# A change to a kernel

A Trainium2 kernel in Tile. Each change is traced through the code before it is run; then its result is given, and at the end why.

## The inputs

From the reference program:

~~~python
D_MODEL = 1024
BATCH = 1
SEQ = 2048
DEPTH = 1
D_MIX = D_MODEL
HEAD_DIM = 64
RWKV_WIDTH = D_MIX // 2
SB_WIDTH = D_MIX - RWKV_WIDTH
RWKV_HEADS = RWKV_WIDTH // HEAD_DIM
SB_HEADS = SB_WIDTH // HEAD_DIM
DECAY_LORA = 64
ICLR_LORA = 64
SHIFT_COLS = 3 * RWKV_WIDTH + DECAY_LORA + ICLR_LORA
RWKV_COLS = SHIFT_COLS + RWKV_WIDTH
SB_COLS = 4 * SB_WIDTH
IN_COLS = RWKV_COLS + SB_COLS
Q_BLOCK = 128
NORM_EPS = 1e-6
GN_EPS = 64e-5
kernel_name = "hymba_rwkv7_stickbreaking_adaln"
_drawn_inputs = setup_inputs
def setup_inputs(seed: int = 0) -> dict:
    key = jax.random.key(seed)
    ks = jax.random.split(key, 20)
    nrm = lambda k, shape, s: s * jax.random.normal(k, shape, jnp.float32)
    return {
        "x": nrm(ks[0], (BATCH, SEQ, D_MODEL), 1.0),
        "c": nrm(ks[1], (BATCH, D_MODEL), 1.0),
        "norm_g": 1.0 + nrm(ks[2], (DEPTH, D_MODEL), 0.05),
        "ada_w": nrm(ks[3], (DEPTH, D_MODEL, 3 * D_MODEL), 0.5 * D_MODEL ** -0.5),
        "ada_b": nrm(ks[4], (DEPTH, 3 * D_MODEL), 0.02),
        "w_in": nrm(ks[5], (DEPTH, D_MODEL, IN_COLS), D_MODEL ** -0.5),
        "w_out": nrm(ks[6], (DEPTH, D_MIX, D_MODEL), D_MIX ** -0.5),
        "tshift_mu": jax.random.uniform(ks[7], (DEPTH, SHIFT_COLS), jnp.float32),
        "decay_w0": jax.random.uniform(ks[8], (DEPTH, RWKV_WIDTH), jnp.float32, minval=-4.0, maxval=1.0),
        "decay_w2": nrm(ks[9], (DEPTH, DECAY_LORA, RWKV_WIDTH), 0.5 * DECAY_LORA ** -0.5),
        "iclr_a0": nrm(ks[10], (DEPTH, RWKV_WIDTH), 0.5),
        "iclr_a2": nrm(ks[11], (DEPTH, ICLR_LORA, RWKV_WIDTH), 0.5 * ICLR_LORA ** -0.5),
        "k_k": 0.85 + nrm(ks[12], (DEPTH, RWKV_WIDTH), 0.05),
        "k_a": 1.0 + nrm(ks[13], (DEPTH, RWKV_WIDTH), 0.05),
        "r_k": nrm(ks[14], (DEPTH, RWKV_HEADS, HEAD_DIM), 0.1),
        "rwkv_ln_w": 1.0 + nrm(ks[15], (DEPTH, RWKV_WIDTH), 0.05),
        "rwkv_ln_b": nrm(ks[16], (DEPTH, RWKV_WIDTH), 0.02),
        "sb_norm_g": 1.0 + nrm(ks[17], (DEPTH, SB_WIDTH), 0.05),
        "final_g": 1.0 + nrm(ks[18], (D_MODEL,), 0.05),
    }
def setup_inputs(seed=0):
    import zlib
    import numpy as np
    out = dict(_drawn_inputs(seed))
    spreads = {}
    factors = {'norm_g': 2.99,
     'ada_b': 3.179,
     'decay_w2': 5.08,
     'k_k': 64.0,
     'k_a': 5.847,
     'rwkv_ln_w': 33.825,
     'rwkv_ln_b': 64.0,
     'sb_norm_g': 34.506}
    for name, (base, spread) in spreads.items():
        noise = np.random.default_rng([zlib.crc32(name.encode()), seed]).standard_normal(out[name].shape)
        drawn = base * np.exp(spread * noise) if base else spread * noise
        out[name] = __import__('jax').numpy.asarray(drawn.astype(out[name].dtype))
    for name, factor in factors.items():
        out[name] = (out[name] * factor).astype(out[name].dtype)
    return out
~~~

## The kernel

This version passes the check below. Parts that the changes do not touch are left out, as marked.

~~~python
import math
from contextlib import ExitStack, nullcontext
import concourse.bass as bass
from concourse import mybir
from concourse.masks import make_identity
F32 = mybir.dt.float32
F32R = mybir.dt.float32r
F16 = mybir.dt.float16
BF16 = mybir.dt.bfloat16
I32 = mybir.dt.int32
AF = mybir.ActivationFunctionType
ALU = mybir.AluOpType
AX = mybir.AxisListType
PSUM = bass.MemoryType.PSUM
DRAM = bass.MemoryType.DRAM
P = 128
D = 1024
KB = D // P
TB = 512
NEG_E = -math.exp(-0.5)
def _bc(ap, shape):
    return ap.to_broadcast(shape)
def _side(*jobs):
    jobs = [[g, 0.0, float(t)] for g, t in jobs]
    while jobs:
        j = min(jobs, key=lambda x: x[1] / x[2])
        try:
            c = next(j[0])
        except StopIteration:
            jobs.remove(j)
            continue
        j[1] += c
        yield c
def _merge(*jobs):
    _run(_side(*jobs))
def _run(gen):
    for _ in gen:
        pass
def trunk(ctx, tc, a, out):
    nc = tc.nc
    PE, V, A, G, DMA = nc.tensor, nc.vector, nc.scalar, nc.gpsimd, nc.sync
    S = a["x"].shape[1]
    NB = S // TB
    x2, out2 = a["x"][0], out[0]
    w_in, ada_w, w_out = a["w_in"][0], a["ada_w"][0], a["w_out"][0]
    cp = ctx.enter_context(tc.tile_pool(name="const", bufs=1))
    sm = ctx.enter_context(tc.tile_pool(name="small", bufs=2))
    hp = ctx.enter_context(tc.tile_pool(name="hT", bufs=max(NB, 4)))
    wp = ctx.enter_context(tc.tile_pool(name="w", bufs=5))
    dp = ctx.enter_context(tc.tile_pool(name="dram", bufs=1, space=DRAM))
    pp = ctx.enter_context(tc.tile_pool(name="ps", bufs=2, space=PSUM))
    def mm_ps(name="mm"):
        return pp.tile([P, TB], F32, tag="mm", bufs=2, name=name)
    def z_ps(name="z"):
        return pp.tile([P, TB], F32, tag="z", bufs=3, name=name)
    def tr_ps(name="tr"):
        return pp.tile([P, TB], F32, tag="tr", bufs=2, name=name)
    def av_ps(name="av"):
        return pp.tile([P, TB], F32, tag="av", bufs=1, name=name)
    ident = cp.tile([P, P], F32, name="ident")
    make_identity(nc, ident)
    ones = cp.tile([P, P], F32, name="ones")
    G.memset(ones, 1.0)
    mhalf = cp.tile([P, 8], F32, name="mhalf")
    G.memset(mhalf, -0.5)
    id2 = cp.tile([P, 64], F32, name="id2")
    V.tensor_copy(out=id2[0:64], in_=ident[0:64, 0:64])
    V.tensor_copy(out=id2[64:128], in_=ident[64:128, 64:128])
    idb = cp.tile([P, P], BF16, name="idb")
    V.tensor_copy(out=idb, in_=ident)
    nmask = cp.tile([P, P], BF16, name="nmask")
    G.memset(nmask, -1e30)
    G.affine_select(out=nmask, in_=nmask, pattern=[[1, P]], compare_op=ALU.is_ge, fill=0.0, base=0,
                    channel_multiplier=-1)
    vecs = [("c", a["c"], 0, 8), ("ng", a["norm_g"], 0, 8), ("bsc", a["ada_b"], D, 8),
# ... lines 76 to 80 left out
    rows = cp.tile([P, P], F32, name="rows")
    col = {}
    r0 = 0
    for i, (nm, ap, off, n) in enumerate(vecs):
# ... lines 85 to 90 left out
    pv = cp.tile([P, nrow], F32, name="pv")
    V.tensor_copy(out=pv, in_=pv_ps[:, 0:nrow])
    def vec(nm, n=1, o=0):
        return pv[:, col[nm] + o:col[nm] + o + n]
    cact = cp.tile([P, 8], F32, name="cact")
    A.activation(out=cact, in_=vec("c", 8), func=AF.Sigmoid)
    V.tensor_tensor(out=cact, in0=cact, in1=vec("c", 8), op=ALU.mult)
    w0h = cp.tile([P, 4], F32, name="w0h")
    V.tensor_scalar(out=w0h, in0=vec("w0", 4), scalar1=0.5, scalar2=None, op0=ALU.mult)
    a0h = cp.tile([P, 4], F32, name="a0h")
    V.tensor_scalar(out=a0h, in0=vec("a0", 4), scalar1=0.5, scalar2=None, op0=ALU.mult)
    kah = cp.tile([P, 4], F32, name="kah")
    V.tensor_scalar(out=kah, in0=vec("ka", 4), scalar1=0.5, scalar2=None, op0=ALU.mult)
    kam = cp.tile([P, 4], F32, name="kam")
    V.tensor_scalar(out=kam, in0=vec("ka", 4), scalar1=-0.5, scalar2=1.0, op0=ALU.mult, op1=ALU.add)
    nkk = cp.tile([P, 4], F32, name="nkk")
    V.tensor_scalar(out=nkk, in0=vec("kk", 4), scalar1=-1.0, scalar2=None, op0=ALU.mult)
    mu1 = cp.tile([P, 13], F32, name="mu1")
    V.tensor_scalar(out=mu1, in0=vec("mu", 13), scalar1=-1.0, scalar2=1.0, op0=ALU.mult, op1=ALU.add)
    hth, htl = [], []
    xblk = {}
    def load_x(b):
        xs = []
        for i in range(4):
            xt = xp_.tile([P, D], F32, tag="xa", name="xt")
            DMA.dma_start(out=xt, in_=x2[b * TB + i * P:b * TB + (i + 1) * P])
            xs.append(xt)
        xblk[b] = xs
    sbk = ctx.enter_context(ExitStack())
    kp = sbk.enter_context(tc.tile_pool(name="kv", bufs=1))
    xctx = ExitStack()
    xp_ = xctx.enter_context(tc.tile_pool(name="xp", bufs=10))
    if True:
        macc = [xp_.tile([P, D], F32, tag="macc", bufs=3, name="macc") for _ in range(3)]
        def mod_row(e, k):
            ad = xp_.tile([P, D], F32, tag="xa", name="ad")
            (A if e == 1 and k % 2 else DMA).dma_start(out=ad, in_=ada_w[k * P:(k + 1) * P, e * D:(e + 1) * D])
            if k == 0:
                V.tensor_scalar(out=macc[e], in0=ad, scalar1=cact[:, 0:1], scalar2=None, op0=ALU.mult)
            else:
                V.scalar_tensor_tensor(out=macc[e], in0=ad, scalar=cact[:, k:k + 1], in1=macc[e],
                                       op0=ALU.mult, op1=ALU.add)
        mod = av_ps()
        for e in range(2):
            for k in range(KB):
                mod_row(e, k)
            if e == 0:
                load_x(0)
            for m in range(8):
                PE.matmul(mod[:, 8 * e + m:8 * e + m + 1], macc[e][:, m * P:(m + 1) * P], ones[:, 0:1],
                          start=True, stop=True)
        shift = cp.tile([P, 8], F32, name="shift")
        V.tensor_tensor(out=shift, in0=mod[:, 0:8], in1=vec("bsh", 8), op=ALU.add)
        gk = cp.tile([P, 8], F32, name="gk")
        V.tensor_tensor(out=gk, in0=mod[:, 8:16], in1=vec("bsc", 8), op=ALU.add)
        V.scalar_tensor_tensor(out=gk, in0=gk, scalar=1.0, in1=vec("ng", 8), op0=ALU.add, op1=ALU.mult)
        bnd = cp.tile([P, 8], F32, name="bnd")
        ash = cp.tile([P, 8], F32, name="ash")
# ... lines 149 to 152 left out
        hsc = cp.tile([P, 8], F32, name="hsc")
        V.tensor_scalar(out=hsc.bitcast(I32), in0=bnd.bitcast(I32), scalar1=0x7F800000, scalar2=None,
                        op0=ALU.bitwise_and)
        his = cp.tile([P, 8], F32, name="his")
        V.tensor_scalar(out=his, in0=hsc, scalar1=2.0 ** -14, scalar2=None, op0=ALU.mult)
        V.reciprocal(out=hsc, in_=his)
        gs = cp.tile([P, 8], F32, name="gs")
        V.tensor_tensor(out=gs, in0=gk, in1=hsc, op=ALU.mult)
        shs = cp.tile([P, 8], F32, name="shs")
        V.tensor_tensor(out=shs, in0=shift, in1=hsc, op=ALU.mult)
    hm = cp.tile([P, 2, 64], F32, name="hm")
# ... lines 164 to 166 left out
    hm2 = cp.tile([P, 2], F32, name="hm2")
    V.tensor_copy(out=hm2, in_=hm[:, :, 0])
    xmask = cp.tile([P, 1, 2, 64], F32, name="xmask")
    fmask = cp.tile([P, 1, 64], F32, name="fmask")
    pidx = xp_.tile([P, 64], I32, tag="pidx", bufs=1, name="pidx")
    cidx = xp_.tile([P, 64], I32, tag="cidx", bufs=1, name="cidx")
# ... lines 173 to 180 left out
    def make_h(b):
        xs = xblk[b]
        for xt in xs:
            st6 = sm.tile([P, 2, 6], F32, name="xst6")
            mv = sm.tile([P, 2], F32, name="xmv")
# ... lines 186 to 188 left out
            ss = sm.tile([P, 1], F32, name="ss")
# ... lines 190 to 192 left out
            rs = sm.tile([P, 1], F32, name="rs")
            G.tensor_tensor(out=rs, in0=ss, in1=mhalf[:, 0:1], op=ALU.pow)
            A.activation(out=xt, in_=xt, func=AF.Copy, scale=rs)
        hh = hp.tile([P, KB, TB], F16, tag="hth", name="hh")
        hl = hp.tile([P, KB, TB], F16, tag="htl", name="hl")
        for k in range(KB):
# ... lines 199 to 201 left out
            h32 = xp_.tile([P, TB], F32, tag="h32", bufs=3, name="h32")
# ... lines 203 to 208 left out
    W = {}
    SB0 = 2176
    WCOL = {"q": (SB0, None), "k": (SB0 + 512, None), "v": (SB0 + 1024, None), "g": (SB0 + 1536, None),
            "r": (1664, None), "z": (1536, 12), "rr": (0, 0), "rk": (512, 4), "rv": (1024, 8)}
    def w_load(kind, j, early=False):
        c0 = WCOL[kind][0] + j * P
        if early:
            raw = xp_.tile([P, D], F32, tag="xa", name="raw").rearrange("p (k c) -> p k c", k=KB)
        else:
            raw = wp.tile([P, KB, P], F32, tag="raw", bufs=1, name="raw")
        DMA.dma_start(out=raw, in_=w_in[:, c0:c0 + P].rearrange("(k p) c -> p k c", p=P))
        wm = sm.tile([P, KB], F32, name="wm")
        V.tensor_reduce(out=wm, in_=raw, axis=AX.X, op=ALU.max, apply_absolute_value=True)
        V.tensor_tensor(out=wm, in0=wm, in1=his, op=ALU.mult)
        m1 = sm.tile([P, 1], F32, name="m1")
        V.tensor_reduce(out=m1, in_=wm, axis=AX.X, op=ALU.max)
        W[kind, j] = (raw, m1)
    def w_split(kind, j):
        raw, m1 = W[kind, j]
        tp = mm_ps("wtp")
        PE.transpose(tp[0:1, 0:P], m1, ident)
        yield 0.1
        m0 = sm.tile([P, 1], F32, name="m0")
        V.tensor_reduce(out=m0[0:1], in_=tp[0:1, 0:P], axis=AX.X, op=ALU.max)
        tq = mm_ps("wtq")
        PE.matmul(tq[:, 0:1], ones[0:1, :], m0[0:1], start=True, stop=True)
        yield 0.1
        mx = sm.tile([P, 1], F32, name="mx")
        V.tensor_scalar(out=mx, in0=tq[:, 0:1], scalar1=1e-30, scalar2=None, op0=ALU.max)
        p2 = sm.tile([P, 1], F32, name="p2")
        V.tensor_scalar(out=p2.bitcast(I32), in0=mx.bitcast(I32), scalar1=0x7F800000, scalar2=None,
                        op0=ALU.bitwise_and)
        uns = sm.tile([P, 1], F32, tag="uns", bufs=8, name="uns")
        V.tensor_scalar(out=uns, in0=p2, scalar1=2.0 ** -14, scalar2=None, op0=ALU.mult)
        ws = sm.tile([P, 1], F32, name="ws")
        V.reciprocal(out=ws, in_=uns)
        rk = sm.tile([P, KB, 1], F32, name="rkw")
        V.tensor_scalar(out=rk[:, :, 0], in0=his, scalar1=ws, scalar2=None, op0=ALU.mult)
        G.tensor_tensor(out=raw, in0=raw, in1=_bc(rk, [P, KB, P]), op=ALU.mult)
        wh = wp.tile([P, KB, P], F16, tag="wh", name="wh")
        wl = wp.tile([P, KB, P], F16, tag="wl", name="wl")
        A.activation(out=wh, in_=raw, func=AF.Copy)
        V.tensor_tensor(out=wl, in0=raw, in1=wh, op=ALU.subtract)
        W[kind, j] = (wh, wl, uns)
        m = WCOL[kind][1]
        if m is not None:
            um = sm.tile([P, 1], F32, tag="um", bufs=8, name="um")
            u1 = sm.tile([P, 1], F32, tag="u1", bufs=8, name="u1")
            V.tensor_tensor(out=um, in0=uns, in1=vec("mu", 1, m + j), op=ALU.mult)
            V.tensor_tensor(out=u1, in0=uns, in1=mu1[:, m + j:m + j + 1], op=ALU.mult)
            W[kind, j] += (um, u1)
    def w_prep(kind, j):
        w_load(kind, j, True)
        _run(w_split(kind, j))
    def inproj(w, b, name):
        wh, wl = w[0], w[1]
        ps = mm_ps(name)
        for k in range(KB):
            PE.matmul(ps, wh[:, k], hth[b][:, k], start=k == 0, stop=False)
            PE.matmul(ps, wh[:, k], htl[b][:, k], start=False, stop=False)
            PE.matmul(ps, wl[:, k], hth[b][:, k], start=False, stop=k == KB - 1)
            yield 0.65
        return ps
    def inproj_tok(w, b, name):
        wh, wl = w[0], w[1]
        ps = mm_ps(name)
        for i in range(4):
            t = slice(i * P, (i + 1) * P)
            for k in range(KB):
                PE.matmul(ps[:, t], hth[b][:, k, t], wh[:, k], start=k == 0, stop=False)
                PE.matmul(ps[:, t], hth[b][:, k, t], wl[:, k], start=False, stop=False)
                PE.matmul(ps[:, t], htl[b][:, k, t], wh[:, k], start=False, stop=k == KB - 1)
                if k % 4 == 3:
                    yield 0.65
        return ps
    ydram = [[dp.tile([P, TB], F32, name=f"y{m}_{b}") for b in range(NB)] for m in range(8)]
    zero1 = cp.tile([P, 1], F32, name="zero1")
    G.memset(zero1, 0.0)
    def shifted(pool, w, b, mrow, carry, dst):
        ps = yield from inproj(w, b, "pss")
        t2 = pool.tile([P, TB + 1], F32, tag="t2", bufs=2, name="t2")
        um, u1 = w[3], w[4]
        A.activation(out=t2[:, 1:TB + 1], in_=ps, func=AF.Copy, scale=um)
        V.tensor_copy(out=t2[:, 0:1], in_=carry)
        nxt = sm.tile([P, 1], F32, tag=f"carry{mrow}", bufs=2, name="nxt")
        V.tensor_copy(out=nxt, in_=t2[:, TB:TB + 1])
        V.scalar_tensor_tensor(out=dst, in0=ps, scalar=u1, in1=t2[:, 0:TB], op0=ALU.mult, op1=ALU.add)
        return nxt
    odram = dp.tile([S, TB], F32, name="odram")
    lzd = [dp.tile([P, TB], F32, name=f"lz{b}") for b in range(NB)]
    gdram = dp.tile([KB, P], F32, name="gdram")
    NST = 4 * NB
    kst, qst = {}, {}
    def proj_q(n):
        j, b = divmod(n, NB)
        wq = W["q", j]
        qt = kp.tile([P, 3, TB], F32R, tag="qt", bufs=2, name="qt")
        ps = yield from inproj(wq, b, "psq")
        A.activation(out=qt[:, 0], in_=ps, func=AF.Copy, scale=wq[2])
        V.scalar_tensor_tensor(out=qt[:, 2], in0=ps, scalar=wq[2], in1=qt[:, 0].bitcast(F32),
                               op0=ALU.mult, op1=ALU.subtract)
        DMA.dma_start(out=qt[64:128, 1].bitcast(F32), in_=qt[64:128, 0].bitcast(F32))
        DMA.dma_start(out=qt[0:64, 1].bitcast(F32), in_=qt[64:128, 0].bitcast(F32))
        DMA.dma_start(out=qt[64:128, 0].bitcast(F32), in_=qt[0:64, 0].bitcast(F32))
        qst[n] = qt
    def proj_k(n):
        j, b = divmod(n, NB)
        wk = W["k", j]
        kt = kp.tile([P, 2, TB], F32R, tag="kt", bufs=NB + 1, name="kt")
        ps = yield from inproj(wk, b, "psk")
        lo = kp.tile([P, TB], F32R, tag="klo", bufs=1, name="klo")
# ... lines 320 to 326 left out
    def proj_v(n):
        j, b = divmod(n, NB)
        wv = W["v", j]
        vt = kp.tile([P, 4, 2, 2, 64], F32R, tag="vt", bufs=NB + 1, name="vt")
        ps = (yield from inproj_tok(wv, b, "psv")).rearrange("p (t h d) -> p t h d", t=4, h=2)
        A.activation(out=vt[:, :, :, 0, :], in_=ps, func=AF.Copy, scale=wv[2])
        V.scalar_tensor_tensor(out=vt[:, :, :, 1, :], in0=ps, scalar=wv[2],
                               in1=vt[:, :, :, 0, :].bitcast(F32), op0=ALU.mult, op1=ALU.subtract)
        kst[n] = (kst[n], vt)
    def proj_g(kind, j, b, pool):
        wg = W[kind, j]
        ps = yield from inproj(wg, b, "psg")
        sg = pool.tile([P, TB], F32, tag="sg", bufs=2, name="sg")
        A.activation(out=sg, in_=ps, func=AF.Sigmoid, scale=wg[2])
        V.scalar_tensor_tensor(out=sg, in0=ps, scalar=wg[2], in1=sg, op0=ALU.mult, op1=ALU.mult)
        DMA.dma_start(out=ydram[j if kind == "r" else 4 + j][b], in_=sg)
    first = []
    def combine(j, b, pool):
        if pool is None:
            both = wp.tile([P, 2, TB], F32, tag="raw", bufs=1, name="both")
            ol, sg = both[:, 0].rearrange("p (q c) -> p q c", q=4), both[:, 1]
        else:
            ol = pool.tile([P, 4, P], F32, tag="ol", bufs=1, name="ol")
            sg = pool.tile([P, TB], F32, tag="sgl", bufs=1, name="sgl")
# ... lines 351 to 361 left out
    NS, NU, LEAD, LAG = 10, 7, 6, 1
    def attend(n_, sb):
        j, b = divmod(n_, NB)
        qt = qst[n_]
        otok = sb.tile([P, 4, 2, 64], F32, tag="otok", bufs=1, name="otok")
        groups = [(h, kb) for h in range(2) for kb in range(b, -1, -1)]
        att, carry, avs = {}, {}, {}
        def scores(i):
# ... lines 370 to 381 left out
            u = sb.tile([P, TB + 1], F32, tag="u", bufs=NU, name="u")
            s = sb.tile([P, TB], F32, tag="s", bufs=NS, name="s")
# ... lines 384 to 396 left out
        def turn(i):
            gi, ks = divmod(i, 4)
            q0 = ks if groups[gi][1] == b else 0
            tp = tr_ps()
            for q in range(q0, 4):
                PE.transpose(tp[:, q * P:(q + 1) * P], att[gi, q][:, ks * P:(ks + 1) * P], ident)
            r = slice(q0 * P, TB)
            ah = sb.tile([P, TB], F32R, tag="ah", bufs=LAG + 1, name="ah")
            al = sb.tile([P, TB], F32R, tag="al", bufs=LAG + 1, name="al")
            A.activation(out=ah[:, r], in_=tp[:, r], func=AF.Copy)
            V.tensor_tensor(out=al[:, r], in0=tp[:, r], in1=ah[:, r].bitcast(F32), op=ALU.subtract)
            return ah, al, r
        def weigh(i, ah, al, r):
            gi, ks = divmod(i, 4)
            h, kb = groups[gi]
            first, last = kb == b and ks == 0, kb == 0 and ks == 3
            if first:
                avs[h] = av_ps()
            av = avs[h]
            vs = kst[NB * j + kb][1][:, ks, h].rearrange("p l d -> p (l d)")
            PE.matmul(av[:, r], vs, ah[:, r], start=first, stop=False, skip_group_check=True)
            PE.matmul(av[:, r], vs, al[:, r], start=False, stop=last, skip_group_check=True)
            if last:
                ot = sb.tile([P, TB], F32, tag="ot", bufs=1, name="ot")
                A.activation(out=ot, in_=av, func=AF.Copy)
                tp = tr_ps("otp").rearrange("p (t x) -> p t x", t=4)
                for q in range(4):
                    PE.matmul(tp[:, q, 0:64], ot[:, q * P:(q + 1) * P], id2, start=True, stop=True)
                A.activation(out=otok[:, :, h, :], in_=tp[:, :, 0:64], func=AF.Copy)
        NI = 4 * len(groups)
# ... lines 427 to 430 left out
        for i in range(NI):
            if i + LEAD < NI:
                yield scores(i + LEAD)
            held.append((i, *turn(i)))
            yield 0.43
            if i >= LAG:
# ... lines 437 to 440 left out
        on = sb.tile([P, TB], F32, tag="ot", bufs=1, name="on").rearrange("p (t d) -> p t d", t=8)
        o8 = otok.rearrange("p t h d -> p (t h) d")
        G.tensor_tensor(out=on, in0=o8, in1=o8, op=ALU.mult)
        ssq = sm.tile([P, 8, 1], F32, name="ssq")
        V.tensor_reduce(out=ssq[:, :, 0], in_=on, axis=AX.X, op=ALU.add)
        V.tensor_scalar(out=ssq, in0=ssq, scalar1=1.0 / 64, scalar2=1e-6, op0=ALU.mult, op1=ALU.add)
        rsq = sm.tile([P, 8, 1], F32, name="rsq")
# ... lines 448 to 452 left out
    def gate_row():
        gr = xp_.tile([P, D], F32, tag="macc", bufs=3, name="gr")
        DMA.dma_start(out=gr[0:1], in_=a["ada_b"][:, 2 * D:3 * D])
        for k in range(KB):
            mod_row(2, k)
        for e in range(2):
            gps = mm_ps("gps")
            PE.matmul(gps[0:1], ones[:, 0:1], macc[2][:, e * TB:(e + 1) * TB], start=True, stop=True)
            V.tensor_tensor(out=gr[0:1, e * TB:(e + 1) * TB], in0=gps[0:1], in1=gr[0:1, e * TB:(e + 1) * TB],
                            op=ALU.add)
        DMA.dma_start(out=gdram.rearrange("(o k) c -> o (k c)", o=1), in_=gr[0:1])
    def proj_qkv(n):
        yield from proj_k(n)
        yield from proj_v(n)
        yield from proj_q(n)
    def make_hs(*bs):
        for b in bs:
            yield from make_h(b)
            if b + 2 < NB:
                load_x(b + 2)
    for kind in "kvq":
# ... lines 474 to 482 left out
    def proj_z(b, pool):
        z2 = pool.tile([P, TB], F32, tag="sg", bufs=2, name="z2")
        cz[0] = yield from shifted(pool, W["z", 0], b, "z", cz[0], z2)
        DMA.dma_start(out=lzd[b], in_=z2)
    def fill(n, sb):
        j, b = divmod(n, NB)
        j2, b2 = divmod(n + 2, NB)
        new = b == 2
        more = j2 < 4
        gk, gb = ("g", 2 * b) if b < 2 else ("r", 2 * b - 4)
        if b == 3 and j < 3:
            yield from w_split("g", j + 1)
        if new:
            yield from w_split("k" if more else "r", j2 if more else j)
            if more:
                w_load("v", j2)
            else:
                w_load("z", 0)
        if more:
            yield from proj_k(n + 2)
        if new and more:
            yield from w_split("v", j2)
            w_load("r", j)
        if more:
            yield from proj_v(n + 2)
        if new and more:
            yield from w_split("r", j)
            w_load("q", j2)
        if n == NST - 1:
            yield from w_split("rk", 0)
            w_load("rr", 0)
        yield from proj_g(gk, j, gb, sb)
        if n == NST - 2:
            yield from w_split("z", 0)
            w_load("rk", 0)
        if n == NST - 1:
            yield from w_split("rr", 0)
            w_load("rv", 0)
        yield from proj_g(gk, j, gb + 1, sb)
        if new and more:
            yield from w_split("q", j2)
            w_load("g", j2)
        if more:
            yield from proj_q(n + 2)
        if j > 0:
            yield from combine(j - 1, b, sb)
        if n == NST - 1:
            yield from w_split("rv", 0)
        if n >= NST - 2:
            for i in range(2):
                yield from proj_z(2 * (n - NST + 2) + i, sb)
        if b == 1:
            w_load("k" if j < 3 else "r", j + 1 if j < 3 else j)
    zeros = sm.tile([P, 64], F32, bufs=1, name="zeros")
    G.memset(zeros, 0.0)
    dts = []
    for i in range(2):
        e = dp.tile([2, 2, 8, 65, 64], F32, name=f"dt{i}")
        for m in range(2):
            for h in range(2):
                DMA.dma_start(out=e[m, h].rearrange("c s t -> s c t")[0:64],
                              in_=_bc(zeros[0:64].rearrange("p (o d) -> p o d", o=1), [64, 8, 64]))
        dts.append(e)
    with tc.tile_pool(name="sb", bufs=2) as sb:
        for n in range(NST):
            b = n % NB
            _merge((attend(n, sb), 2 * (3.4 + 5.2 * b) + 0.9), (fill(n, sb), 26.5 if n < NST - 2 else 21.5))
    sbk.close()
    HS = [slice(0, 64), slice(64, 128)]
    KS = [slice(64, 128), slice(0, 64)]
    SB, SK = [0, 1], [1, 0]
    rwk = ctx.enter_context(ExitStack())
    rc = rwk.enter_context(tc.tile_pool(name="rwc", bufs=1, reuse_waits="tile"))
    rst = rc.tile([P, TB], F32, name="rst")
    G.memset(rst, 1.0)
    G.memset(rst.rearrange("p (c t) -> p c t", t=64)[:, :, 0:1], 0.0)
    w2 = rc.tile([P, TB], F32, name="w2")
    DMA.dma_start(out=w2[0:64], in_=a["decay_w2"][0])
    DMA.dma_start(out=w2[64:128], in_=a["iclr_a2"][0])
    rw = rwk.enter_context(tc.tile_pool(name="rw", bufs=1, reuse_waits="tile"))
    rpk = ExitStack()
    rp_ = rpk.enter_context(tc.tile_pool(name="rp", bufs=1, reuse_waits="tile"))
    ep = rp_.tile([P, 8, 65], F32, name="ep")
    G.memset(ep[:, :, 0:1], 1.0)
    pr = rp_.tile([64, 2 * 256 + 80], F32, name="pr")
    G.memset(pr, 0.0)
    G.memset(pr[:, 256:512:17], 1.0)
    pb = rp_.tile([64, 256 + 80], F32, name="pb")
    G.memset(pb, 0.0)
    def view(t, o, *dims):
        return bass.AP(tensor=t.tensor, offset=t.offset + o, ap=[list(t.ap[0])] + [list(d) for d in dims])
    def invert():
        pt = rp_.tile([64, 512], F32, tag="pt", name="pt")
        yb = rp_.tile([64, 64], F32, tag="yb", name="yb")
        o = 256
        def mult(out, a, c):
            V.tensor_tensor(out=out, in0=a, in1=c, op=ALU.mult)
        def addup(out, a):
            V.tensor_reduce(out=out, in_=a, axis=AX.X, op=ALU.add)
# ... lines 582 to 605 left out
    for i in range(3):
        e = rw.tile([P, P], F32, name=f"sbd{i}")
        G.memset(e, 0.0)
        sbd.append(e)
    def cv8(ap):
        return ap.rearrange("p (c t) -> p c t", t=64)
    blk, car = {}, {}
    def rw_start(j):
        bork = rp_.tile([P, P], F32, tag="bork", bufs=2, name="bork")
        V.tensor_scalar(out=bork, in0=hm.rearrange("p h d -> p (h d)"), scalar1=vec("rk", 1, j),
                        scalar2=None, op0=ALU.mult)
        car[j] = [zero1, zero1, zero1, bork]
    def stage_p(n):
        j, b = divmod(n, NB)
        B = blk[n] = {}
# ... lines 621 to 623 left out
        lz = rp_.tile([P, TB], F32, tag="lz", name="lz")
        A.dma_start(out=lz, in_=lzd[b])
        rt = rp_.tile([P, TB], F32, tag="rt", name="rt")
        kt = rp_.tile([P, TB], F32, tag="kt", name="kt")
        vt = B["vt"] = rw.tile([P, TB], F32, tag="vt", bufs=2, name="vt")
        ar = B["ar"] = rw.tile([P, 8, 2, 64], F32, tag="ar", bufs=3, name="ar")
        bk = B["bk"] = rw.tile([P, 8, 2, 64], F32, tag="bk", name="bk")
        dc = B["dc"] = sm.tile([P, 8, 1], F32, tag="dc", bufs=4, name="dc")
        def shift_in(i, w, name, dst):
            cr[i] = yield from shifted(rp_, w, b, name, cr[i], dst)
        A.activation(out=lz[0:64], in_=lz[0:64], func=AF.Tanh)
        lw = rp_.tile([P, TB], F32, tag="lw", name="lw")
        th = rp_.tile([P, TB], F32, tag="th", name="th")
# ... lines 637 to 650 left out
        def keys():
            kn = rp_.tile([P, TB], F32, tag="kn", name="kn")
            A.activation(out=kn, in_=kt, func=AF.Copy, scale=nkk[:, j:j + 1])
            sq = rp_.tile([P, TB], F32, tag="tmp", name="sq")
            A.activation(out=sq, in_=kn, func=AF.Square)
            ks = rp_.tile([P, TB + 1], F32, tag="t2", bufs=2, name="ks")[:, 0:TB]
# ... lines 657 to 662 left out
            nt = rp_.tile([P, 8, 1], F32, name="nt")
            V.tensor_scalar(out=nt[:, :, 0], in0=pn[:, 0:8], scalar1=1e-24, scalar2=-2.0, op0=ALU.max, op1=ALU.mult)
            V.reciprocal(out=nt, in_=nt)
            nr = rp_.tile([P, TB], F32, tag="tmp", name="nr")
# ... lines 667 to 686 left out
        PE.matmul(pbo, cr[3], rt, start=True, stop=True)
        yield 0.85
        xv = rw.tile([P, TB], F32, tag="xv", name="xv")
        V.tensor_tensor(out=xv, in0=pbo, in1=vt, op=ALU.mult)
        B["xv"] = dp.tile([P, TB], F32, tag="xvd", bufs=4, name="xvd")
        DMA.dma_start(out=B["xv"], in_=xv)
    def stage_x(n):
        B = blk[n]
        ar, bk, dt = B["ar"], B["bk"], dts[n % 2]
        mn, ml = [], []
        for g in range(2):
            mn.append(rw.tile([P, 4, 2, 64], F32, tag="mn", bufs=4, name="mn"))
            ml.append(rw.tile([P, 4, 2, 64], F32, tag="ml", bufs=5, name="ml"))
# ... lines 700 to 709 left out
        def MN(ch):
            return mn[ch // 4][:, ch % 4]
        def ML(ch):
            return ml[ch // 4][:, ch % 4]
        B["MN"], B["ML"] = MN, ML
        dn = dp.tile([2, 8, 65, 64], F32, tag="dn", bufs=2, name="dn")
# ... lines 716 to 725 left out
        t16 = B["t16"] = rw.tile([P, 2, 8, 64], F32, tag="t16", name="t16")
# ... lines 727 to 729 left out
    def stage_t(n):
        B = blk[n]
        bk, vt, MN = B["bk"], B["vt"], B["MN"]
        tm = B["tm"] = rw.tile([P, 8, 2, 64], F32, tag="tm", bufs=2, name="tm")
# ... lines 734 to 739 left out
        zg = B["zg"] = rw.tile([P, 8, 2, 64], F32, tag="zg", bufs=2, name="zg")
# ... lines 741 to 753 left out
        bvs = B["bvs"] = rw.tile([P, 8, 64], F32, tag="bvs", bufs=2, name="bvs")
        A.activation(out=bvs, in_=bvp, func=AF.Copy)
    def stage_l(n):
        B = blk[n]
        MN, t16 = B["MN"], B["t16"]
        rf = B["rf"] = rw.tile([P, 8, 64], F32, tag="rf", bufs=2, name="rf")
# ... lines 760 to 765 left out
        ft = rw.tile([P, 8, 64], F32, tag="ft", name="ft")
        V.tensor_tensor(out=ft, in0=fp, in1=_bc(fmask, [P, 8, 64]), op=ALU.mult)
        cur = t16[:, 1]
        for i in range(3):
            xp = z_ps("xp").rearrange("p (c d) -> p c d", c=8)
# ... lines 771 to 775 left out
            nxt = rf if i != 1 else rw.tile([P, 8, 64], F32, tag="rh", name="rh")
# ... lines 777 to 779 left out
    def stage_c(n):
        j, b = divmod(n, NB)
        B = blk[n]
        ML, rf, ar, bvs, zg, dc, tm = (B[k] for k in ("ML", "rf", "ar", "bvs", "zg", "dc", "tm"))
        if b == 0:
            for h in range(2):
                G.memset(sbd[state[0] % 3][HS[h], h * 64:h * 64 + 64], 0.0)
        ysb = B["ysb"] = rw.tile([P, 4, 2, 64], F32, tag="ysb", name="ysb")
        for g in range(2):
            rp = tr_ps("rp").rearrange("p (c h d) -> p c h d", c=4, h=2)
            sp = av_ps("sp").rearrange("p (c e d) -> p c e d", c=4, e=2)
            for cc in range(4):
                ch = 4 * g + cc
                st, sn = sbd[state[0] % 3], sbd[(state[0] + 1) % 3]
                PE.matmul(rp[:, cc].rearrange("p h d -> p (h d)"), ar[:, ch].rearrange("p m t -> p (m t)"), st,
                          start=True, stop=False, skip_group_check=True)
                last = b == NB - 1 and ch == 7
                yield 1
                if not last:
                    sd = rw.tile([P, P], F32, tag="sd", bufs=2, name="sd")
                    A.activation(out=sd, in_=st, func=AF.Copy, scale=dc[:, ch])
                ws = rw.tile([P, 64], F32, tag="ws", bufs=2, name="ws")
                for h in range(2):
                    V.tensor_tensor(out=ws[HS[h]], in0=rp[0:64, cc, h], in1=bvs[HS[h], ch], op=ALU.add)
                for h in range(2):
                    PE.matmul(sp[HS[h], cc, 0], rf[HS[h], ch], ws[HS[h]], start=True, stop=True)
                yield 1
                for h in range(2):
                    A.activation(out=zg[HS[h], ch, h, :], in_=sp[HS[h], cc, 0], func=AF.Copy)
                for h in range(2):
                    if not last:
                        PE.matmul(sp[HS[h], cc, 1], tm[:, ch, h, :], zg[:, ch, h, :], start=True, stop=True)
                        V.scalar_tensor_tensor(out=sn[HS[h], h * 64:h * 64 + 64], in0=sp[HS[h], cc, 1],
                                               scalar=dc[HS[h], ch], in1=sd[HS[h], h * 64:h * 64 + 64],
                                               op0=ALU.mult, op1=ALU.add)
                for h in range(2):
                    PE.matmul(rp[64:128, cc, h], ML(ch)[:, h, :], zg[:, ch, h, :], start=False, stop=True,
                              skip_group_check=True)
                state[0] += 1
                yield 1
            for e in range(2):
                (A.activation if e else V.tensor_copy)(out=ysb[HS[e], 2 * g:2 * g + 2], in_=rp[64:128, e::2],
                                                       **({"func": AF.Copy} if e else {}))
    def stage_g(n):
        j, b = divmod(n, NB)
        B = blk.pop(n)
        ysb = B["ysb"]
        xv = rw.tile([P, TB], F32, tag="xv", name="xvr")
        DMA.dma_start(out=xv, in_=B["xv"])
        gv = rw.tile([P, TB], F32, tag="gv", name="gv")
        DMA.dma_start(out=gv, in_=ydram[j][b])
        st6 = sm.tile([P, 8, 6], F32, name="st6")
        mv = sm.tile([P, 8, 2], F32, name="mv")
        for q in range(8):
            V.bn_stats(out=st6[:, q], in_=ysb[:, q // 2, q % 2])
            V.bn_aggr(out=mv[:, q], in_=st6[:, q])
        vr = sm.tile([P, 8, 1], F32, name="vr")
        V.tensor_scalar(out=vr, in0=mv[:, :, 1:2], scalar1=64e-5, scalar2=None, op0=ALU.add)
        G.tensor_tensor(out=vr[:, :, 0], in0=vr[:, :, 0], in1=mhalf, op=ALU.pow)
        y8 = ysb.rearrange("p c h d -> p (c h) d")
        G.tensor_tensor(out=y8, in0=y8, in1=_bc(mv[:, :, 0:1], [P, 8, 64]), op=ALU.subtract)
        G.tensor_tensor(out=y8, in0=y8, in1=_bc(vr, [P, 8, 64]), op=ALU.mult)
        yield 1.5
        tp = z_ps("ytp")
        for i in range(4):
            PE.transpose(tp[:, i * P:(i + 1) * P], ysb[:, i].rearrange("p h d -> p (h d)"), ident)
        yield 0.44
        V.scalar_tensor_tensor(out=xv, in0=tp, scalar=vec("lnw", 1, j), in1=xv, op0=ALU.mult, op1=ALU.add)
        V.scalar_tensor_tensor(out=xv, in0=xv, scalar=vec("lnb", 1, j), in1=gv, op0=ALU.add, op1=ALU.mult)
        DMA.dma_start(out=ydram[j][b], in_=xv)
    def stage_pw(n):
        j, b = divmod(n, NB)
        if b == 0:
            rw_start(j)
        if j < 3 and 0 < b < 3:
            yield from w_split(("rk", "rr")[b - 1], j + 1)
        if j > 0 and b == 0:
            yield from w_split("rv", j)
        yield from stage_p(n)
        if j < 3 and b < 3:
            w_load(("rk", "rr", "rv")[b], j + 1)
    def stage_gtl(n):
        gn = stage_g(n - 1) if n > 0 else iter(())
        yield 1.0
        yield next(gn, 0)
        if n + 1 < NST:
            yield from stage_t(n + 1)
        yield from gn
        if n + 1 < NST:
            yield from stage_l(n + 1)
    def combines():
        for b in range(NB):
            yield from combine(3, b, None)
# ... lines 873 to 875 left out
    def load_wout(k2):
        wh = hp.tile([P, 2, D], F32R, tag="hth", name="woh")
        wl = hp.tile([P, 2, D], F32R, tag="htl", name="wol")
        for e in range(2):
            k = 2 * k2 + e
            raw = wp.tile([P, D], F32, tag="raw", bufs=1, name="wor")
# ... lines 882 to 889 left out
    def load_y(b, e):
        yt = []
        for m2 in range(4):
            t = op.tile([P, 2, 2 * P], F32, tag="yt", bufs=4, name="yt")
            for m in range(2):
                A.dma_start(out=t[:, m], in_=ydram[2 * m2 + m][b][:, 2 * e * P:2 * (e + 1) * P])
            yt.append(t)
        ys[b, e] = yt
    def split_y(b, i):
        hi, lo = [], []
        yt = ys[b, i // 2]
        for m4 in range(2):
            h = wp.tile([P, 4, P], F32R, tag="wh", name="yh")
            l = wp.tile([P, 4, P], F32R, tag="wl", name="yl")
# ... lines 904 to 911 left out
    def out_proj(b):
        if (b, 0) not in ys:
            load_y(b, 0)
        nxt = split_y(b, 0)
        load_y(b, 1)
        for i in range(4):
            yh, yl = nxt
            ro = slice(b * TB + i * P, b * TB + (i + 1) * P)
            xt = op.tile([P, D], F32, tag="xr", bufs=2, name="xr")
            DMA.dma_start(out=xt, in_=x2[ro])
            for n in range(2):
                ns = slice(n * TB, (n + 1) * TB)
                ps = mm_ps("po")
                for k in range(8):
                    wh, wl = woh[k // 2][:, k % 2, ns], wol[k // 2][:, k % 2, ns]
                    h, l = yh[k // 4][:, k % 4], yl[k // 4][:, k % 4]
                    PE.matmul(ps, h, wh, start=k == 0, stop=False)
                    PE.matmul(ps, h, wl, start=False, stop=False)
                    PE.matmul(ps, l, wh, start=False, stop=k == 7)
                    yield 0.65
                if n == 0 and i < 3:
                    nxt = split_y(b, i + 1)
                yg = op.tile([P, TB], F32, tag="yg", bufs=1, name="yg")
                V.tensor_tensor(out=yg, in0=ps, in1=gate[:, ns], op=ALU.mult)
                G.tensor_tensor(out=xt[:, ns], in0=xt[:, ns], in1=yg, op=ALU.add)
            junk = wp.tile([P, D], F32, tag="raw", bufs=1, name="junk")
            ss = sm.tile([P, 1], F32, name="ssf")
            A.activation(out=junk, in_=xt, func=AF.Square, accum_out=ss)
            V.tensor_scalar(out=ss, in0=ss, scalar1=1.0 / D, scalar2=1e-6, op0=ALU.mult, op1=ALU.add)
            rs = sm.tile([P, 1], F32, name="rsf")
            G.tensor_tensor(out=rs, in0=ss, in1=mhalf[:, 0:1], op=ALU.pow)
            V.scalar_tensor_tensor(out=xt, in0=xt, scalar=rs, in1=fg, op0=ALU.mult, op1=ALU.mult)
            DMA.dma_start(out=out2[ro], in_=xt)
    for n in range(NST):
        jobs = [(stage_c(n), 24), (stage_gtl(n), 9.4)]
        if n + 2 < NST:
            jobs.append((stage_pw(n + 2), 22.5))
        if n == NST - 2:
            _run(load_wout(3))
        if 0 <= n - (NST - 5) < 3:
            jobs.append((load_wout(n - (NST - 5)), 2))
        if n >= NST - 2:
            jobs.append((out_proj(n - NST + 2), 42))
        _merge(*jobs)
        if n + 3 == NST:
            rpk.close()
            op = rwk.enter_context(tc.tile_pool(name="op", bufs=1, reuse_waits="tile"))
            load_y(0, 0)
            gate = op.tile([P, D], F32, name="gate")
            A.dma_start(out=gate, in_=gdram.rearrange("(o k) c -> o (k c)", o=1).to_broadcast([P, D]))
            fg = op.tile([P, D], F32, name="fg")
            A.dma_start(out=fg, in_=a["final_g"].rearrange("(o d) -> o d", o=1).to_broadcast([P, D]))
    _merge((stage_g(NST - 1), 2), (out_proj(NB - 2), 42))
    _run(out_proj(NB - 1))
_INS = ["x", "c", "norm_g", "ada_w", "ada_b", "w_in", "w_out", "tshift_mu", "decay_w0", "decay_w2",
        "iclr_a0", "iclr_a2", "k_k", "k_a", "r_k", "rwkv_ln_w", "rwkv_ln_b", "sb_norm_g", "final_g"]
def kernel(**inputs):
    import numpy as np
    import concourse.bacc as bacc
    import concourse.tile as tile
    from concourse.bass_utils import run_bass_kernel_spmd
    nc = bacc.Bacc("TRN2", target_bir_lowering=False, num_devices=1)
    arrays, aps = {}, {}
    for name in _INS:
        arr = np.ascontiguousarray(inputs[name])
        arrays[f"in_{name}"] = arr
        aps[name] = nc.dram_tensor(f"in_{name}", arr.shape, mybir.dt.from_np(arr.dtype), kind="ExternalInput").ap()
    o = nc.dram_tensor("out_0", inputs["x"].shape, F32, kind="ExternalOutput").ap()
    with tile.TileContext(nc) as tc:
        with ExitStack() as ctx:
            trunk(ctx, tc, aps, o)
    r = run_bass_kernel_spmd(nc, [arrays], core_ids=[0])
    return r.results[0]["out_0"]
~~~

## The check

Each version is built for the chip and then run in the instruction-level simulator with its race detector on. The run must end, and the outputs must be finite and agree with the reference within bounds. A version can fail by a data race, a semaphore race, a deadlock, NaN or inf, wrong values, a read of memory that it has not written, or a refusal by the build. The simulator fills memory that was never written with NaN and refuses most reads of bytes that still belong to an earlier tile. Tile gives a tile its slot at its first write; tiles of one tag take their slots in the order in which the code first writes them, while other ready work may be reordered; a deadlock over slots is found when the kernel is built.

## Change 1, to the kernel above

~~~diff
--- before.py
+++ after.py
@@ -31,24 +31,55 @@
             continue
         j[1] += c
         yield c
+def _prio(tc, gen, off):
+    while True:
+        with tc.high_priority(off):
+            try:
+                c = next(gen)
+            except StopIteration:
+                return
+        yield c
 def _merge(*jobs):
     _run(_side(*jobs))
 def _run(gen):
     for _ in gen:
         pass
-def trunk(ctx, tc, a, out):
-    nc = tc.nc
+class _Slots:
+    def __init__(self, mem, used, bufs):
+        self.mem, self.used, self.bufs, self.rings = mem, used, bufs, {}
+    def tile(self, shape, dtype, name, tag=None, bufs=None):
+        tag = tag or name
+        n = self.bufs if bufs is None else bufs
+        ring = self.rings.setdefault(tag, [[], 0])
+        size = math.prod(shape[1:]) * (2 if dtype in (F16, BF16) else 4) // 4
+        if len(ring[0]) < n:
+            assert self.used[0] + size <= self.mem.shape[1]
+            ring[0].append(self.used[0])
+            self.used[0] += -(-size // 8) * 8
+        o = ring[0][ring[1] % n]
+        buf = self.mem[:, o:o + size]
+        ring[1] += 1
+        if dtype != F32:
+            buf = buf.bitcast(dtype)
+        dims = " ".join(f"d{i}" for i in range(1, len(shape)))
+        return buf.rearrange(f"p ({dims}) -> p {dims}", **{f"d{i}": shape[i] for i in range(2, len(shape))})
+def trunk(nc, a, out):
+    import concourse.tile as tile
+    ctx = ExitStack()
     PE, V, A, G, DMA = nc.tensor, nc.vector, nc.scalar, nc.gpsimd, nc.sync
     S = a["x"].shape[1]
     NB = S // TB
     x2, out2 = a["x"][0], out[0]
     w_in, ada_w, w_out = a["w_in"][0], a["ada_w"][0], a["w_out"][0]
-    cp = ctx.enter_context(tc.tile_pool(name="const", bufs=1))
-    sm = ctx.enter_context(tc.tile_pool(name="small", bufs=2))
-    hp = ctx.enter_context(tc.tile_pool(name="hT", bufs=max(NB, 4)))
-    wp = ctx.enter_context(tc.tile_pool(name="w", bufs=5))
-    dp = ctx.enter_context(tc.tile_pool(name="dram", bufs=1, space=DRAM))
-    pp = ctx.enter_context(tc.tile_pool(name="ps", bufs=2, space=PSUM))
+    mem = ctx.enter_context(nc.sbuf_tensor("kept", [P, 24320], F32))[:, :]
+    used = [0]
+    cp, hp, wp = (_Slots(mem, used, n) for n in (1, max(NB, 4), 5))
+    def dram(name, shape):
+        return nc.dram_tensor(name, shape, F32, kind="Internal").ap()
+    stage = ExitStack()
+    tc = stage.enter_context(tile.TileContext(nc, schedule_with_timeline_sim=True, name="attention"))
+    sm = stage.enter_context(tc.tile_pool(name="small", bufs=2))
+    pp = stage.enter_context(tc.tile_pool(name="ps", bufs=2, space=PSUM))
     def mm_ps(name="mm"):
         return pp.tile([P, TB], F32, tag="mm", bufs=2, name=name)
     def z_ps(name="z"):
@@ -116,7 +147,7 @@
             DMA.dma_start(out=xt, in_=x2[b * TB + i * P:b * TB + (i + 1) * P])
             xs.append(xt)
         xblk[b] = xs
-    sbk = ctx.enter_context(ExitStack())
+    sbk = stage.enter_context(ExitStack())
     kp = sbk.enter_context(tc.tile_pool(name="kv", bufs=1))
     xctx = ExitStack()
     xp_ = xctx.enter_context(tc.tile_pool(name="xp", bufs=10))
@@ -238,7 +269,7 @@
         p2 = sm.tile([P, 1], F32, name="p2")
         V.tensor_scalar(out=p2.bitcast(I32), in0=mx.bitcast(I32), scalar1=0x7F800000, scalar2=None,
                         op0=ALU.bitwise_and)
-        uns = sm.tile([P, 1], F32, tag="uns", bufs=8, name="uns")
+        uns = wp.tile([P, 1], F32, tag="uns", bufs=8, name="uns")
         V.tensor_scalar(out=uns, in0=p2, scalar1=2.0 ** -14, scalar2=None, op0=ALU.mult)
         ws = sm.tile([P, 1], F32, name="ws")
         V.reciprocal(out=ws, in_=uns)
@@ -252,8 +283,8 @@
         W[kind, j] = (wh, wl, uns)
         m = WCOL[kind][1]
         if m is not None:
-            um = sm.tile([P, 1], F32, tag="um", bufs=8, name="um")
-            u1 = sm.tile([P, 1], F32, tag="u1", bufs=8, name="u1")
+            um = wp.tile([P, 1], F32, tag="um", bufs=8, name="um")
+            u1 = wp.tile([P, 1], F32, tag="u1", bufs=8, name="u1")
             V.tensor_tensor(out=um, in0=uns, in1=vec("mu", 1, m + j), op=ALU.mult)
             V.tensor_tensor(out=u1, in0=uns, in1=mu1[:, m + j:m + j + 1], op=ALU.mult)
             W[kind, j] += (um, u1)
@@ -281,7 +312,7 @@
                 if k % 4 == 3:
                     yield 0.65
         return ps
-    ydram = [[dp.tile([P, TB], F32, name=f"y{m}_{b}") for b in range(NB)] for m in range(8)]
+    ydram = [[dram(f"y{m}_{b}", [P, TB]) for b in range(NB)] for m in range(8)]
     zero1 = cp.tile([P, 1], F32, name="zero1")
     G.memset(zero1, 0.0)
     def shifted(pool, w, b, mrow, carry, dst):
@@ -294,9 +325,9 @@
         V.tensor_copy(out=nxt, in_=t2[:, TB:TB + 1])
         V.scalar_tensor_tensor(out=dst, in0=ps, scalar=u1, in1=t2[:, 0:TB], op0=ALU.mult, op1=ALU.add)
         return nxt
-    odram = dp.tile([S, TB], F32, name="odram")
-    lzd = [dp.tile([P, TB], F32, name=f"lz{b}") for b in range(NB)]
-    gdram = dp.tile([KB, P], F32, name="gdram")
+    odram = dram("odram", [S, TB])
+    lzd = [dram(f"lz{b}", [P, TB]) for b in range(NB)]
+    gdram = dram("gdram", [KB, P])
     NST = 4 * NB
     kst, qst = {}, {}
     def proj_q(n):
@@ -537,7 +568,7 @@
     G.memset(zeros, 0.0)
     dts = []
     for i in range(2):
-        e = dp.tile([2, 2, 8, 65, 64], F32, name=f"dt{i}")
+        e = dram(f"dt{i}", [2, 2, 8, 65, 64])
         for m in range(2):
             for h in range(2):
                 DMA.dma_start(out=e[m, h].rearrange("c s t -> s c t")[0:64],
@@ -551,7 +582,13 @@
     HS = [slice(0, 64), slice(64, 128)]
     KS = [slice(64, 128), slice(0, 64)]
     SB, SK = [0, 1], [1, 0]
-    rwk = ctx.enter_context(ExitStack())
+    stage.close()
+    stage = ExitStack()
+    tc = stage.enter_context(tile.TileContext(nc, name="rwkv"))
+    sm = stage.enter_context(tc.tile_pool(name="small", bufs=2))
+    dp = stage.enter_context(tc.tile_pool(name="dram", bufs=1, space=DRAM))
+    pp = stage.enter_context(tc.tile_pool(name="ps", bufs=2, space=PSUM))
+    rwk = stage.enter_context(ExitStack())
     rc = rwk.enter_context(tc.tile_pool(name="rwc", bufs=1, reuse_waits="tile"))
     rst = rc.tile([P, TB], F32, name="rst")
     G.memset(rst, 1.0)
@@ -943,7 +980,7 @@
             V.scalar_tensor_tensor(out=xt, in0=xt, scalar=rs, in1=fg, op0=ALU.mult, op1=ALU.mult)
             DMA.dma_start(out=out2[ro], in_=xt)
     for n in range(NST):
-        jobs = [(stage_c(n), 24), (stage_gtl(n), 9.4)]
+        jobs = [(_prio(tc, stage_c(n), 100), 24), (stage_gtl(n), 9.4)]
         if n + 2 < NST:
             jobs.append((stage_pw(n + 2), 22.5))
         if n == NST - 2:
@@ -963,12 +1000,13 @@
             A.dma_start(out=fg, in_=a["final_g"].rearrange("(o d) -> o d", o=1).to_broadcast([P, D]))
     _merge((stage_g(NST - 1), 2), (out_proj(NB - 2), 42))
     _run(out_proj(NB - 1))
+    stage.close()
+    ctx.close()
 _INS = ["x", "c", "norm_g", "ada_w", "ada_b", "w_in", "w_out", "tshift_mu", "decay_w0", "decay_w2",
         "iclr_a0", "iclr_a2", "k_k", "k_a", "r_k", "rwkv_ln_w", "rwkv_ln_b", "sb_norm_g", "final_g"]
 def kernel(**inputs):
     import numpy as np
     import concourse.bacc as bacc
-    import concourse.tile as tile
     from concourse.bass_utils import run_bass_kernel_spmd
     nc = bacc.Bacc("TRN2", target_bir_lowering=False, num_devices=1)
     arrays, aps = {}, {}
@@ -977,8 +1015,6 @@
         arrays[f"in_{name}"] = arr
         aps[name] = nc.dram_tensor(f"in_{name}", arr.shape, mybir.dt.from_np(arr.dtype), kind="ExternalInput").ap()
     o = nc.dram_tensor("out_0", inputs["x"].shape, F32, kind="ExternalOutput").ap()
-    with tile.TileContext(nc) as tc:
-        with ExitStack() as ctx:
-            trunk(ctx, tc, aps, o)
+    trunk(nc, aps, o)
     r = run_bass_kernel_spmd(nc, [arrays], core_ids=[0])
     return r.results[0]["out_0"]
~~~

### Trace

1. The hunks in order.
 - `_prio` is new: it runs each `next(gen)` inside `tc.high_priority(off)`. `_Slots` is new: rings of column ranges in one SBUF array.
 - `trunk` opens `kept`, [P, 24320] F32. `cp`, `hp` and `wp` become `_Slots`, a `dram` helper replaces the DRAM pool, and a first TileContext "attention" holds `sm` and `pp`.
 - `sbk` now enters `stage`.
 - `uns`, `um` and `u1` move from `sm` to `wp`, with 8 buffers each.
 - `ydram`, `odram`, `lzd`, `gdram` and `dts` become internal DRAM tensors.
 - After `sbk.close()` the first context closes. A second, "rwkv", rebinds `tc`, `sm`, `pp` and creates `dp`; `rwk` enters the new stage.
 - `stage_c` is wrapped with `_prio(tc, ..., 100)`. Closing calls are added, and `kernel` calls `trunk(nc, aps, o)`.

2. Sizes in `kept`. `hth` is [P, 8, 512] F16: 4096*2//4 = 2048 words, times 4 slots = 8192; `htl` is the same, so 16384. `wh` and `wl` are 512 words, 5 slots each: 5120. `raw` is 1024. Together 22528 words.
 The visible constants are ident 128, ones 128, mhalf 8, id2 64, idb 64, nmask 64, rows 128, pv at most 128, cact 8, five four-column vectors 40, mu1 16, eight [P, 8] vectors 64, hm 128, hm2 8, xmask 128, fmask 64, zero1 8, which gives 1176. The three 8-slot scalar rings take 192.
 The total is at most 23896 words of 24320, or 95584 of 97280 bytes. 1696 bytes remain for any constant in the left-out lines. The visible set clears `assert self.used[0] + size <= self.mem.shape[1]`.

3. Do later users of one ring have the size of its first user? `hth` is reused by `woh`, [P, 2, 1024] F32R = 2048 words. `wh` is reused by `yh`, [P, 4, 128] F32R = 512. `raw` is reused by `both` (2*512), `wor` (1024) and `junk` (1024). All equal their first size, so `self.mem[:, o:o + size]` stays in its slot. Each start is a multiple of 32 bytes, so the F16, BF16 and F32R bitcasts are aligned. The rearrange yields [P, KB, TB], whose partition is still dim 0, as the Trainium skill's SBUF page requires of an operand.

4. The real difference: a pool tile keeps its slot until its last accessor, while a `_Slots` ring advances at `tile()` in code order. An old tile read later in the code than the new tile's write would get new data. Each ring needs its last read before its reuse. Start with `hth`: blocks 0 to 3 fill slots 0 to 3, and `load_wout` takes them again.
 NST = 16. At n = 11 `load_wout(0)` takes slot 0 while `stage_pw(13)` reads block 1; block 0 was last read by `stage_pw(12)` at n = 10. At n = 12 slot 1 is taken while `stage_pw(14)` reads block 2. At n = 13 slot 2 is taken while `stage_pw(15)` reads block 3. Slot 3 is taken at n = 14 by `_run(load_wout(3))`, when no `stage_pw` remains. No slot is overwritten early.

5. `wh`/`wl`, modulo 5. Four splits precede the loop (k0, v0, q0, g0, some in left-out lines). At n = 2, k1 takes slot 4. Supposing the prologue order k, v, q, g, v1 takes slot 0 (k0, last read by `proj_k(3)` at n = 1), r0 takes slot 1 (v0, same), q1 slot 2, and g1 at n = 3 slot 3 (g0, last read at n = 1). Each next j repeats this shift of five.
 At the end: r3 is index 19, slot 4 (k3, last read at n = 13); z0 slot 0 (v3); rk0 slot 1 (r2); rr0 slot 2 (q3); rv0 slot 3 (g3, last read by `proj_g` at n = 13). All are dead.

6. The same ring in "rwkv": rk1 slot 4, rr1 slot 0, rv1 slot 1. rv1 is split at `stage_pw(4)`; slot 1 held rk0, last read at `stage_pw(3)`. Then rk2 slot 2 (rr0), rr2 slot 3 (rv0), rv2 slot 4 (rk1), rk3 slot 0, rr3 slot 1, rv3 slot 2. The first `split_y` comes at n = 14 with indices 33 and 34: slots 3 and 4, after every `stage_pw`. `out_proj` holds two pairs at once, four slots of five. `um` and `u1` of eight buffers return only after seven further splits, and each is dead by then.

7. `raw`, one slot. Does another writer fall between a `w_load` and its `w_split`? In attention: load k at b = 1; then split k, load v, split v, load r, split r, load q, split q, load g; split g at b = 3. The two alternate strictly. At the end: split r, load z, split z, load rk, split rk, load rr, split rr, load rv, split rv. `combine` there uses `sb`, not `raw`.
 In "rwkv": load rk at the end of `stage_pw(0)`, split in `stage_pw(1)`, and so on; rv3 is split at n = 10. `load_wout` starts at n = 11 and `junk` at n = 14. The open place is `combine(3, b, None)`, which takes `both` from `raw`. The lines that start `combines()` are left out, so its order against `stage_pw(0)` and `stage_pw(1)` cannot be checked.

8. Do tiles cross the context boundary? `sm` tiles die with "attention". `W` entries used later hold wh, wl, uns, um, u1: all are in `wp`, which is what the moved lines provide. A pending pair `(raw, m1)` with `m1` in `sm` would be lost, but `w_split("rv", 0)` at n = 15 consumes the last. `cz[0]` is used only by `proj_z`, in attention. `car[j]` starts from `zero1` in `cp` and a `bork` of the new stage. `hm`, `fmask`, `mu1`, `nkk`, `mhalf`, `ident` are in `cp`. Nothing printed reads a dead tile.

9. Closures: `mm_ps` and the others read `pp` as a variable of `trunk`, so the rebinding reaches them; likewise `sm` and `tc`. `dp` is unbound during attention; its printed uses, `xvd` and `dn`, are in stages of the second context. `xp_`, `kp` and `sb` close within the first one. `rwk` nests in `stage`, so `stage.close()` unwinds it.

10. DRAM data across the boundary: `ydram`, `odram`, `lzd`, `gdram` and `dts` are written in attention and read in rwkv. The first context ends with a drain and a barrier of all engines, and by its end those DMAs have completed. Within attention, `ydram` is written by `proj_g` and `combine` and read by `combine`; within rwkv it is written by `combine` and `stage_g` and read by both and by `load_y`. The DMA page of the Trainium skill orders two such DMAs only through the first's completion semaphore. That wait must come from access tracking on a plain DRAM tensor, and the same holds for `kept`. The printed lines show ordinary accesses traced inside a TileContext, with no untracked block around them.

11. Does `_prio` break PSUM accumulation? In `stage_c`, `rp` of chunk cc+1 starts with `start=True`, which by the Trainium skill's PSUM page clears bits over the bank; `ML(cc)` must run first with `start=False`. Both get the same boost, and the next `st` is `sn`, written only after `sp` of this chunk. The ML matmul needs just `zg`, which the `sp[.., 1]` matmul also needs, and it precedes the next one in code. Both touch the same `rp` tile on TensorE. The relative order of these two matmuls is therefore unaltered by the wrapper.

12. Does the boost make a slot deadlock? The shared tags `tr`, `av`, `sd`, `ws` are still first written in code order. A tile of `stage_c` cannot pass an earlier tile of its tag, whatever its priority, and `return` inside the `with` exits the priority cleanly. No new holder or wait is added.

13. Weighing. All visible rings reuse a slot only after its last read in code order, sizes match, and values that cross the boundary live in `kept` or DRAM. The riskiest new access is `both` in the single-slot `raw` ring, partly hidden; the riskiest visible one is `load_wout` over `hth`, closed by `if 0 <= n - (NST - 5) < 3`. If something fails, wrong values through an early ring reuse or a race on the raw memory come first. The forecast is a pass.

Verdict before the run: it passes the check (chance of passing: 68 in 100).

### Result

The version was refused by the build.

~~~text
ValueError: Not enough space for pool "xp" with 58.5 kb per partition, max_allocated=0 in MemoryType.SB. There was 57.65625 kb per partition left
  Pool allocated at kernel.py:153
  line 1018, in kernel: trunk(nc, aps, o)
  line 585, in trunk: stage.close()
~~~

## Trying a fix

The message says that pool "xp" needs 58.5 kb per partition and 57.65625 kb were left: 0.84375 kb, or 216 F32 words, are missing. The printed tags give exactly 58.5: `xa` 40, `macc` 12, `h32` 6, `pidx` and `cidx` 0.5. Below it stand `kv` with 54 kb, `small`, and `kept`, which the change reserves as [P, 24320], 95 kb, whatever the rings use. Step 2 puts the rings at no more than 23896 words from printed lines, so the slack of `kept` starves `xp`. A repair must release at least 216 words and leave the rings whole. Cutting buffers of `xp` or `kv` would alter the pipeline; trimming the unused tail of `kept` does not. 24000 releases 320 words and leaves 104 above step 2's count.

~~~diff
--- before.py
+++ after.py
@@ -72,5 +72,5 @@
     x2, out2 = a["x"][0], out[0]
     w_in, ada_w, w_out = a["w_in"][0], a["ada_w"][0], a["w_out"][0]
-    mem = ctx.enter_context(nc.sbuf_tensor("kept", [P, 24320], F32))[:, :]
+    mem = ctx.enter_context(nc.sbuf_tensor("kept", [P, 24000], F32))[:, :]
     used = [0]
     cp, hp, wp = (_Slots(mem, used, n) for n in (1, max(NB, 4), 5))
~~~

The trim gives 1.25 kb back, so 58.90625 kb face the 58.5 kb of `xp`. The printed tags of `sb`, which opens later, add up to about 58.3 kb and should fit too. Left-out constants may take 104 words or more, since `pv` was counted at its maximum; otherwise the assert in `_Slots.tile` stops the build. The second context was never reached in this build, so its pools, the boosted `stage_c` and the order of `both` in the `raw` ring remain untested risks. Chance of passing: 71 in 100.

The patched version was refused by the build.

~~~text
DOES NOT COMPILE: [INTERNAL_ERROR] [NCC_INLA001] Unhandled exception with message: === BIR verification failed ===
Reason: Instruction output is consumed by FP32r matmult I-26250 but is not rounded to FP32r
Instruction: I-72
Opcode: DMACopy
Instruction Source: (DMACopy: I-72)Source Kernel "kernel:"File "kernel.py",line 117
Output index: 0
Argument AP:
Access Pattern: [[24000,8],[1,128]]
Offset: 456
Memory Location: {kept}@SB<0,16512>(128x96000)#Internal DebugInfo: <kept||[128, 24000]>
[cut]
~~~

### A second try, on top of the first

The space fault is gone: both contexts were scheduled, and a refusal that it hid now shows. The named DMA writes `kept` at offset 456: ident 128, ones 128, mhalf 8, id2 64, idb 64, nmask 64, hence `rows`. It shares no bytes with an F32R tile, so the verifier evidently judges writers by memory location. The change laid constants, F16 rings and the F32R tiles `woh`, `wol`, `yh`, `yl` into one location, and `out_proj` feeds those to F32R matmuls; I-26250 is likely one. Other printed F32R tiles come from pools. A second array for the rings would still mix F16 writes with F32R reads, and fresh tiles for the 64 kb of output weights lack room. The repair reads the four operands as F32, whose matmul makes no rounding demand, while the writes still round.

~~~diff
--- before.py
+++ after.py
@@ -963,4 +963,5 @@
                     wh, wl = woh[k // 2][:, k % 2, ns], wol[k // 2][:, k % 2, ns]
                     h, l = yh[k // 4][:, k % 4], yl[k // 4][:, k % 4]
+                    wh, wl, h, l = (t.bitcast(F32) for t in (wh, wl, h, l))
                     PE.matmul(ps, h, wh, start=k == 0, stop=False)
                     PE.matmul(ps, h, wl, start=False, stop=False)
~~~

With F32 views on both sides of all three matmuls, no printed matmul reads `kept` as F32R, so the demand on its writers falls away. The stored halves are unchanged and F32 multiplies them at least as precisely, so the values should hold. A left-out F32R matmul on a constant would bring the refusal back. The simulator has not yet run this version: the hidden order of `both` in the `raw` ring and accesses to `kept` across the two contexts are untested. Chance of passing: 66 in 100.

The patched version passed the check.

The run confirms that 24000 words satisfy `xp` and the rings, and that F32 views satisfy the verifier; not run on a chip. The last patch cures the refusal: plain F32 matmuls consume the four operands. It gives up F32R arithmetic in `out_proj`. The other place to mend is the allocation: a location whose writers all round to F32R. That fresh tiles "lack room" was not counted and rests partly on left-out lines.

## Why change 1 failed

Two rules decide the case, each from a build message. The first: a pool must fit in what is left per partition beside every reservation and pool then open. Before the change, `const`, `hT` and `w` were pools that took only what their tags needed, so unused words cost nothing.

The second: what an F32R matmul consumes must come from instructions whose output the build takes as rounded to F32R. The build named a writer whose bytes hold no matmul operand of that kind and gave `kept` as its location, so the demand was evidently applied to the location as a whole. The old pools gave `rows`, the F16 tiles and the F32R tiles tensors of their own, and an F32 or F16 write never counted as a writer of `woh` or `yh`. One tensor under all `_Slots` rings removed that separation, although the bytes of `rows` and of the rings stay disjoint.

The patched version passes with the shared tensor kept, because its printed matmuls read that tensor only as F32 or F16; that the build accepts it shows that no matmul in the left-out lines brings the demand back.

The trace in hindsight. Step 2 went wrong by stopping halfway. It counted at most 23896 used words against 24320 and closed on "The visible set clears `assert self.used[0] + size <= self.mem.shape[1]`". That tests the inside of the reservation; nothing tested the reservation against SBUF.

Adding `xp` (58.5 KiB), `kv` (54) and `kept` (95) would have left 512 bytes of the roughly 208 KiB that the Trainium skill's SBUF page calls usable. The printed `sm` tiles alone exceed that even unpadded: `zeros` 256, `xst6` 96, and `wm`, `rkw`, `ssq`, `rsq` at 64 each already make 608.

Step 3 missed the second fault. It checked size, alignment and partition of the `bitcast` views, but did not ask who else writes the tensor that an F32R matmul reads.

Step 13 inherited both gaps, ranking ring reuse and a race first and never space or the build's dtype rule. The ring counts of steps 4 to 6 recount correctly. The patched version ran with the rings, the boost and the context boundary of steps 10 to 12 unchanged and passed; `both` in the `raw` ring, named in step 13 as the riskiest access, caused no failure there.

To carry over. When pools that size themselves are replaced by one fixed reservation, add the whole reservation, not its used part, to every pool open at the same time, and compare that with the usable SBUF per partition in bytes. Then ask which dtype rules the build applies per tensor: an F32R operand that shares a tensor with other writers may be refused.
